# A change to a kernel

A Trainium2 kernel in Tile. Each change is traced through the code before it is run; then its result is given, and at the end why.

## The inputs

From the reference program:

~~~python
D_MODEL = 2048
BATCH = 1
SEQ = 512
DEPTH = 1
DEC_BATCH = 1
DEC_SEQ = 64
PAST_LEN = 256
CHUNK = 64
D_MIX = D_MODEL
D_RWKV = D_MIX // 2
D_S5 = D_MIX - D_RWKV
HEAD_SIZE = 64
N_HEADS = D_RWKV // HEAD_SIZE
DECAY_LORA = 64
AAA_LORA = 64
GATE_LORA = 160
N_SHIFT = 3 * D_RWKV + DECAY_LORA + AAA_LORA + GATE_LORA
N_IN = N_SHIFT + D_S5
S5_GROUP = 16
S5_GROUPS = D_S5 // S5_GROUP
S5_STATE = 64
D_FF = -(-8 * D_MODEL // (3 * 256)) * 256
ALPHA = (2 * DEPTH) ** 0.25
BETA = (8 * DEPTH) ** -0.25
LN_EPS = 1e-5
GN_EPS = 64e-5
kernel_name = 'rwkv7_s5_hymba_streaming_step'
_first_inputs = setup_inputs
~~~

The reference program's inputs, by name, type and shape:

~~~text
x_prompt: float32 [1, 512, 2048]
x_sample: float32 [1, 64, 2048]
cache_shift: float32 [1, 1, 1, 3360]
state_wkv: float32 [1, 1, 16, 64, 64]
state_s5_re: float32 [1, 1, 64, 64]
state_s5_im: float32 [1, 1, 64, 64]
ln_in_g: float32 [2048]
ln_in_b: float32 [2048]
w_in: float32 [1, 2048, 4384]
mu_shift: float32 [1, 3360]
w0: float32 [1, 1024]
w_lora_up: float32 [1, 64, 1024]
a0: float32 [1, 1024]
a_lora_up: float32 [1, 64, 1024]
g_lora_up: float32 [1, 160, 1024]
k_k: float32 [1, 1024]
k_a: float32 [1, 1024]
r_k: float32 [1, 16, 64]
gn_g: float32 [1, 1024]
gn_b: float32 [1, 1024]
s5_a_re: float32 [1, 64, 64]
s5_a_im: float32 [1, 64, 64]
s5_log_dt: float32 [1, 64]
s5_b_re: float32 [1, 64, 64, 16]
s5_b_im: float32 [1, 64, 64, 16]
s5_c_re: float32 [1, 64, 16, 64]
s5_c_im: float32 [1, 64, 16, 64]
s5_d: float32 [1, 64, 16]
glu_w: float32 [1, 1024, 1024]
glu_b: float32 [1, 1024]
w_out: float32 [1, 2048, 2048]
ln1_g: float32 [1, 2048]
ln1_b: float32 [1, 2048]
ffn_w1: float32 [1, 2048, 5632]
ffn_w3: float32 [1, 2048, 5632]
ffn_w2: float32 [1, 5632, 2048]
ln2_g: float32 [1, 2048]
ln2_b: float32 [1, 2048]
~~~

## The kernel

This version passes the check below. Parts that the changes do not touch are left out, as marked.

~~~python
import math
from contextlib import ExitStack
import concourse.bass as bass
import concourse.tile as tile
from concourse import mybir
from concourse._compat import with_exitstack
F32 = mybir.dt.float32
F32R = mybir.dt.float32r
I32 = mybir.dt.int32
AF = mybir.ActivationFunctionType
ALU = mybir.AluOpType
AX = mybir.AxisListType
PSUM = bass.MemoryType.PSUM
DRAM = bass.MemoryType.DRAM
P = 128
D = 2048
KT = 16
NT = 576
HF = 288
NCH = 9
C = 64
NSH = 3360
DFF = 5632
NG = 72
ALPHA = 2.0 ** 0.25
GN_EPS = 64e-5
LN_EPS = 1e-5
DEC = math.exp(-0.5)
_CONSTS = {}
# ... lines 30 to 46 left out
HC = C // 2
NCONST = 3 * P + HC + 3 * C + 2
@with_exitstack
def tile_hybrid_step(ctx: ExitStack, tc: tile.TileContext, a, o, dbg=None):
    nc = tc.nc
    dbg = dbg or {}
    V = nc.vector
    S = nc.scalar
    T = nc.tensor
    G = nc.gpsimd
    cst = ctx.enter_context(tc.tile_pool(name="cst", bufs=1))
    drp = ctx.enter_context(tc.tile_pool(name="drp", bufs=1, space=DRAM))
    big = ctx.enter_context(tc.tile_pool(name="big", bufs=4))
    wraw = ctx.enter_context(tc.tile_pool(name="wraw", bufs=3))
    wsp = ctx.enter_context(tc.tile_pool(name="wsp", bufs=3))
    tp2 = ctx.enter_context(tc.tile_pool(name="tp2", bufs=3))
    cons = cst.tile([P, NCONST], F32, name="cons")
# ... lines 64 to 70 left out
    def dump(name, ap):
        if name in dbg:
            nc.sync.dma_start(dbg[name], ap)
    def dump_at(name, ap, *idx):
        if name in dbg:
            nc.sync.dma_start(dbg[name][idx], ap)
    def bc(ap, n):
        return ap.unsqueeze(len(ap.shape)).broadcast_to([*ap.shape, n])
    def bcm(ap, n):
        return ap.unsqueeze(1).broadcast_to([ap.shape[0], n, *ap.shape[1:]])
    def h2(ap):
        return ap.rearrange("p (a b) -> p a b", a=2)
    def tt(out, x, y, op):
        V.tensor_tensor(out, x, y, op)
    def stt(out, x, s, y, op0, op1):
        V.scalar_tensor_tensor(out, x, s, y, op0, op1)
    def rsqrt(pool, xe, eps=None):
        shp = list(xe.shape)
        if eps is not None:
            x, xe = xe, pool.tile(shp, F32, tag="rs_x", name="rs_x")
            V.tensor_scalar(xe, x, eps, None, ALU.add)
        y = pool.tile(shp, F32, tag="rs_y", name="rs_y")
        t1 = pool.tile(shp, F32, tag="rs_t", name="rs_t")
# ... lines 94 to 102 left out
    def mm(out, w, x, **kw):
        T.matmul(out, w, x, **kw)
        m, n = w.shape[-1], x.free_size() if hasattr(x, "free_size") else math.prod(x.shape[1:])
        if w.dtype == F32R:
            Clock.t += max(n / 2.4 + 3, m * 0.81)
        else:
            Clock.t += 2 * max(n / 1.2 + 3, m * 0.83, 27) * (1 if m == P else 0.75)
    def tr(out, x, i_):
        T.transpose(out, x, i_)
        Clock.t += max(x.shape[-1], x.shape[0]) * 0.85
    def flip(out, in_, q):
        mm(out, in_, ident[q, q], start=True, stop=True, skip_group_check=True)
# ... lines 115 to 118 left out
    pd = psA.enter_context(tc.tile_pool(name="pd", bufs=2, space=PSUM))
    psr = psA.enter_context(tc.tile_pool(name="psr", bufs=1, space=PSUM))
    def small(tag):
        return psr.tile([P, 512], F32, tag=tag, name=tag)
    def t2_(nm):
        return tp2.tile([P, NT], F32, tag="t", name=nm)
    def flat(name):
        ap = a[name]
        pat = {1: "n -> n", 2: "o n -> (o n)", 3: "o n k -> (o n k)", 4: "o p q n -> (o p q n)"}[len(ap.shape)]
        return ap if len(ap.shape) == 1 else ap.rearrange(pat)
    real = {"mu": "mu_shift", "cache": "cache_shift", "s5_d": "s5_d"}
    def load_vecs(group, gi, pool):
        n = sum(k for _, k in group)
        nat = pool.tile([n, P], F32, name=f"nat{gi}")
        r0 = 0
# ... lines 134 to 143 left out
        pv = cst.tile([P, n], F32, name=f"pv{gi}")
        V.tensor_copy(pv, pt[:, :n])
        r0 = 0
# ... lines 147 to 149 left out
    xh = [big.tile([P, 8, NT], F32R, tag="big", name=f"xh{i}") for i in range(2)]
    xl = [big.tile([P, 8, NT], F32R, tag="big", name=f"xl{i}") for i in range(2)]
    x0d = drp.tile([D, NT], F32, name="x0d")
    od = drp.tile([D // 2, NT], F32, name="od")
    ud = drp.tile([D // 2, 8, NG], F32, name="ud")
    yd = drp.tile([D // 2, 8, NG], F32, name="yd")
    zd = drp.tile([D // 2, NT], F32, name="zd")
    rtd = [drp.tile([P, 32, NG], F32, name=f"rtd{i}") for i in range(2)]
    rkd = drp.tile([D // 2 * 3, NT], F32, name="rkd")
    bvd = drp.tile([D // 2, NT], F32, name="bvd")
    lwd = drp.tile([3, D // 2, NT], F32, name="lwd")
    md = [drp.tile([2, NCH, C, C], F32, name=f"md{i}") for i in range(2)]
    td = [drp.tile([2, NCH, C, C], F32, name=f"td{i}") for i in range(2)]
    kd = drp.tile([D // 2, 8, P], F32, name="kd")
    rk = ExitStack()
    rc = rk.enter_context(tc.tile_pool(name="rc", bufs=1))
    shp = rk.enter_context(tc.tile_pool(name="shp", bufs=1))
    pbp = rk.enter_context(tc.tile_pool(name="pbp", bufs=1))
    lrx = ExitStack()
    lr = lrx.enter_context(tc.tile_pool(name="lr", bufs=1, side="right"))
    with tc.tile_pool(name="lnp", bufs=1) as lnp, tc.tile_pool(name="lns", bufs=2) as lns, \
            tc.tile_pool(name="lnx", bufs=16) as lnx:
        xs = []
        toks = [(a["x_prompt"][0, 128 * i:128 * i + 128, :], 128) for i in range(4)] + [(a["x_sample"][0], 64)]
        for i, (src, n) in enumerate(toks):
            xt = lnp.tile([n, D], F32, name=f"xt{i}")
# ... lines 176 to 180 left out
        mv = lns.tile([P, 5, 2], F32, name="mv")
        V.memset(mv[:, 4, :], 1.0)
        def moments(i):
            xt, n = xs[i]
            st = lns.tile([n, 4, 6], F32, name="st")
            for q in range(4):
                V.bn_stats(st[:, q, :], xt[:, 512 * q:512 * q + 512])
            V.bn_aggr(mv[:n, i, :], st)
        def scale(i0, i1):
            rs = rsqrt(lns, mv[:, i0:i1, 1], LN_EPS)
            nb = lns.tile([P, i1 - i0], F32, name="nb")
            stt(nb, mv[:, i0:i1, 0], -1.0, rs, ALU.mult, ALU.mult)
            for i in range(i0, i1):
                (xt, n), j = xs[i], i - i0
                if i:
                    V.tensor_scalar(xt, xt, mv[:n, i, 0:1], rs[:n, j:j + 1], ALU.subtract, ALU.mult)
                else:
                    S.activation(xt, xt, AF.Identity, bias=nb[:n, j:j + 1], scale=rs[:n, j:j + 1])
        late = []
        def turn_in(k, i0, i1):
# ... lines 201 to 205 left out
            x = lnx.tile([P, 320], F32, tag="x", name="x")[:, :t1 - t0]
# ... lines 207 to 231 left out
    dp = cst.tile([P, 80], F32, name="dp")
# ... lines 233 to 244 left out
    def load4(src):
        raw = wraw.tile([P, 512], F32, tag="raw", name="raw")
        nc.sync.dma_start(raw.rearrange("p (k c) -> p k c", c=P), src.rearrange("(k p) c -> p k c", p=P))
        wh = wsp.tile([P, 512], F32R, tag="wh", name="wh")
        wl = wsp.tile([P, 512], F32R, tag="wl", name="wl")
        S.copy(wh, raw)
        tt(wl, raw, wh.bitcast(F32), ALU.subtract)
        return [(wh[:, P * k:P * k + P], wl[:, P * k:P * k + P]) for k in range(4)]
    def gmm3(ps, ws, xhk, xlk, first, last):
        for h in range(2):
            n = 0
            for w, xh_, xl_ in zip(ws, xhk, xlk):
                for wp_, xp in ((w[0], xh_), (w[0], xl_), (w[1], xh_)):
                    mm(ps[h], wp_, xp[:, h * HF:(h + 1) * HF], start=first and n == 0, stop=last and n == 11)
                    n += 1
                    if n % 4 == 0:
                        yield 0
    def halves(tag="pb"):
        return [pd.tile([P, 512], F32, tag=tag, name=tag)[:, :HF] for _ in range(2)]
    def gproj(src, col, xhs, xls):
        ps = halves()
        n4 = 2 * len(xhs)
        for q in range(n4):
            with tc.high_priority(offset=Clock.lead):
                ws = load4(src[q * 512:(q + 1) * 512, col:col + P])
            yield from gmm3(ps, ws, [xhs[q // 2][:, (q % 2) * 4 + k, :] for k in range(4)],
                            [xls[q // 2][:, (q % 2) * 4 + k, :] for k in range(4)], q == 0, q == n4 - 1)
        return ps
    def run(g):
        while True:
            try:
                next(g)
            except StopIteration as e:
                return e.value
    def proj(*args):
        return run(gproj(*args))
    def projs(srcs, xhs, xls):
        ps = [halves() for _ in srcs]
        n4 = 2 * len(xhs)
        for q in range(n4):
            for (src, col), p_ in zip(srcs, ps):
                with tc.high_priority(offset=Clock.lead):
                    ws = load4(src[q * 512:(q + 1) * 512, col:col + P])
                run(gmm3(p_, ws, [xhs[q // 2][:, (q % 2) * 4 + k, :] for k in range(4)],
                         [xls[q // 2][:, (q % 2) * 4 + k, :] for k in range(4)], q == 0, q == n4 - 1))
        return ps
    def hs(ap):
        return [ap[:, :HF], ap[:, HF:NT]]
    w_in = a["w_in"][0]
    nsh = rc.tile([P, 2, 27], F32, name="nsh")
    def gshifted(col, i):
        ps = yield from gproj(w_in, col, xh, xl)
        pb = pbp.tile([P, NT + 1], F32, tag="pbuf", name="pbuf")
        V.memset(pb[:, 0:1], 0.0)
        for d_, p_ in zip(hs(pb[:, 1:]), ps):
            S.copy(d_, p_)
        out = shp.tile([P, NT], F32, tag="psh", name="psh")
# ... lines 302 to 304 left out
        fix = pbp.tile([P, 1], F32, tag="fix", name="fix")
# ... lines 306 to 309 left out
    def shifted(*args):
        return run(gshifted(*args))
    def u_tile(bt):
        ps = proj(w_in, NSH + bt * P, xh, xl)
        ut = t2_("ut").rearrange("p (j n) -> p j n", j=8)
        for h in range(2):
            S.copy(ut[:, ::-1, 36 * h:36 * h + 36].rearrange("p j n -> p n j"),
                   ps[h].rearrange("p (n j) -> p n j", j=8))
        nc.sync.dma_start(ud[bt * P:(bt + 1) * P], ut)
# ... lines 319 to 321 left out
    s5c = s5x.enter_context(tc.tile_pool(name="s5c", bufs=1))
    s5p = s5x.enter_context(tc.tile_pool(name="s5p", bufs=8))
    rtp = ExitStack()
    rtb = rtp.enter_context(tc.tile_pool(name="rtb", bufs=1))
    def t5_(nm):
        return s5p.tile([P, NT], F32, tag="t5", name=nm)
    if True:
        M = 32
        natre = rtb.tile([32, 7, P], F32, name="natre")
        for i, nm in enumerate(("s5_a_re", "s5_a_im", "state_s5_re", "state_s5_im")):
            nc.sync.dma_start(natre[:, i, :], (a[nm][0] if i < 2 else a[nm][0, 0]).rearrange("(m e) p -> m (e p)", e=2))
        ld = s5c.tile([32, 2], F32, name="ld")
        nc.sync.dma_start(ld, a["s5_log_dt"][0].rearrange("(m e) -> m e", e=2))
        V.tensor_copy(natre[:, 4, :].rearrange("m (e p) -> m e p", e=2), bc(ld, 64))
        for i, nm in enumerate(("state_s5_re", "state_s5_im")):
# ... lines 337 to 340 left out
        sp = s5c.tile([P, 7, M], F32, name="sp")
# ... lines 342 to 344 left out
        def tmp(name, n=M):
            return rtb.tile([P, n], F32, tag=name, name=name)
        MAGIC = 12582912.0
# ... lines 348 to 370 left out
        rho = s5c.tile([P, M], F32, name="rho")
# ... lines 372 to 378 left out
        c1 = 6.28125
        c2 = 1.9350051879882812e-03
# ... lines 381 to 385 left out
        r2 = tmp("r2")
# ... lines 387 to 398 left out
        ure = s5c.tile([P, M], F32, name="ure")
        uim = s5c.tile([P, M], F32, name="uim")
# ... lines 401 to 407 left out
            def v(t):
                if len(sh) == 1:
                    return t
                if len(sh) == 2:
                    return t.rearrange("p (a b) -> p a b", a=sh[0])
                return t.rearrange("p (a b c) -> p a b c", a=sh[0], b=sh[1])
# ... lines 414 to 420 left out
        def renorm(re, im):
            m1, m2 = tmp("m1"), tmp("m2")
            tt(m1, re, re, ALU.mult)
            tt(m2, im, im, ALU.mult)
            tt(m1, m1, m2, ALU.add)
            V.tensor_scalar(m1, m1, -0.5, 1.5, ALU.mult, ALU.add)
            tt(re, re, m1, ALU.mult)
            tt(im, im, m1, ALU.mult)
        pwre = s5c.tile([P, 9, M], F32, name="pwre")
        pwim = s5c.tile([P, 9, M], F32, name="pwim")
# ... lines 431 to 444 left out
        rtre = rtb.tile([P, M, NG], F32, name="rtre")
        rtim = rtb.tile([P, M, NG], F32, name="rtim")
# ... lines 447 to 465 left out
        t2 = tmp("t2")
# ... lines 467 to 475 left out
        fre = s5c.tile([P, M], F32, name="fre")
        fim = s5c.tile([P, M], F32, name="fim")
# ... lines 478 to 480 left out
        lh = s5c.tile([P, 2, M], F32, name="lh")
        cmul(lh[:, 0], lh[:, 1], pwre[:, 8, :], pwim[:, 8, :], h0re, h0im, M)
        hfin = s5c.tile([P, 2, 2, M], F32, name="hfin")
        bre = t5_("bre")[:, :512].rearrange("p (m k) -> p m k", k=16)
        bim = t5_("bim")[:, :512].rearrange("p (m k) -> p m k", k=16)
        for t_, nm in ((bre, "s5_b_re"), (bim, "s5_b_im")):
            for e in range(2):
                nc.sync.dma_start(t_[64 * e:64 * e + 64], a[nm][0, e::2].rearrange("m p k -> p m k"))
        bbre = s5c.tile([P, M, 16], F32, name="bbre")
        bbim = s5c.tile([P, M, 16], F32, name="bbim")
        cmul(bbre, bbim, bre, bim, bc(fre, 16), bc(fim, 16), 512)
        ct = s5c.tile([P, 2, 2, M, 16], F32, name="ct")
        pws = s5c.tile([P, 2, 2, 9, M], F32, name="pws")
# ... lines 494 to 512 left out
        s5w = s5x.enter_context(tc.tile_pool(name="s5w", bufs=2))
        def matrices(bt):
# ... lines 515 to 517 left out
            cl = s5w.tile([P, 2, 4, 9, 16], F32, name="cl")
# ... lines 519 to 528 left out
            bqt = s5w.tile([P, 2, 4, P], F32, name="bqt")
# ... lines 530 to 534 left out
            bd = s5w.tile([P, 2, 4, 2, 16], F32, name="bd", bufs=1)
# ... lines 536 to 545 left out
            ks = s5w.tile([P, 240], F32, name="ks", bufs=1)
# ... lines 547 to 551 left out
            tp = s5w.tile([P, 8, P], F32, name="tp")
# ... lines 553 to 555 left out
        def pair(nm):
            return t5_(nm).rearrange("p (i m n) -> p i m n", i=2, m=4)
        def states(bt, cl, bqt, tp):
            ms = slice(4 * bt, 4 * bt + 4)
            u8 = s5w.tile([P, 8, NG], F32, name="u8")
# ... lines 561 to 584 left out
            xs_ = s5w.tile([P, 2, 4, NG + 1], F32, name="xs")
# ... lines 586 to 609 left out
    ldc, lrt, sgh, sgl, sgb = (lr.tile([P, NT], F32R, name=nm) for nm in ("ldc", "lrt", "sgh", "sgl", "sgb"))
    lo_, hi_ = slice(0, 64), slice(64, 128)
    s_ = shifted(3072, 24)
# ... lines 613 to 617 left out
    for i, col in enumerate((3200, NSH - P)):
        s_ = shifted(col, 25 + i)
        S.activation(s_, s_, AF.Tanh, scale=0.5)
# ... lines 621 to 630 left out
    QS = (slice(0, 64), slice(64, 128))
    def lora(pairs, tag):
        for h in range(2):
            ps = small(tag)[:, :HF]
            for i, (w_, x_) in enumerate(pairs):
                mm(ps, w_, x_[:, h * HF:(h + 1) * HF], start=i == 0, stop=i == len(pairs) - 1)
            yield slice(h * HF, (h + 1) * HF), ps
    def lowrank(hp):
        h1, fs = slice(hp, hp + 1), hp * P
        raw = lr.tile([P, 4, P], F32, tag="raw", name="raw")
# ... lines 641 to 646 left out
        uh = lr.tile([P, 4, P], F32R, tag="uh", name="uh")
        ul = lr.tile([P, 3, P], F32R, tag="ul", name="ul")
# ... lines 649 to 663 left out
    def grkv(i, hp):
        t_ = yield from gshifted(1024 * i + hp * P, 8 * i + hp)
        nc.sync.dma_start(rkd[1024 * i + hp * P:1024 * i + hp * P + P, :], t_)
    def jn(ap):
        return ap.rearrange("p (n j) -> p j n", j=8)
    def gelu(i):
        yt, u_ = t2_("ta"), t2_("tb")
        nc.sync.dma_start(yt, yd[i * P:(i + 1) * P].rearrange("p j n -> p (j n)"))
        nc.sync.dma_start(u_, ud[i * P:(i + 1) * P].rearrange("p j n -> p (j n)"))
        ytv = yt.rearrange("p (j n) -> p j n", j=8)
        stt(ytv, u_.rearrange("p (j n) -> p j n", j=8)[:, ::-1, :], par["s5_d"][:, i:i + 1], ytv, ALU.mult, ALU.add)
        z = t2_("tc")
        S.activation(jn(z), ytv, AF.Gelu_apprx_tanh)
        nc.sync.dma_start(zd[i * P:(i + 1) * P], z)
# ... lines 678 to 695 left out
    for i, nm in enumerate(("s5re_p", "s5im_p", "s5re_s", "s5im_s")):
# ... lines 697 to 700 left out
    xp_ = rk.enter_context(tc.tile_pool(name="xp", bufs=1))
    wp = rk.enter_context(tc.tile_pool(name="wp", bufs=5))
    r1 = rk.enter_context(tc.tile_pool(name="r1", bufs=1))
    r2 = rk.enter_context(tc.tile_pool(name="r2", bufs=2))
    r3 = rk.enter_context(tc.tile_pool(name="r3", bufs=3))
# ... lines 706 to 711 left out
    def cv(ap):
        return ap.rearrange("p (c t) -> p c t", t=C)
    def wt(name):
        return wp.tile([P, NT], F32, tag="w", name=name)
    class Weave:
        def __init__(self, *streams):
            self.streams = [[g, Clock.t, None] for g in streams]
            self.marks = {}
        def mark(self, name, after=0.0):
            self.marks[name] = Clock.t + after
# ... lines 722 to 740 left out
    class Pair:
        def __init__(self, hp):
            self.hp, self.h1 = hp, slice(hp, hp + 1)
        def prep(self):
            hp, h1, fs = self.hp, self.h1, self.hp * P
            def ld(nm, src):
                t_ = xp_.tile([P, NT], F32, tag=nm, name=nm)
                nc.sync.dma_start(t_, src[fs:fs + P])
                return t_
# ... lines 750 to 752 left out
            self.sn = r1.tile([P, C], F32, tag="sn", name="sn")
# ... lines 754 to 756 left out
            B = wt("B")
# ... lines 758 to 768 left out
            nm = r1.tile([P, 5, 2], F32, tag="nm", name="nm")
            nmw = [wt("nmw")[:, :4 * P].rearrange("p (b h f) -> p b h f", h=2, f=C),
                   r1.tile([C, 1, 2, C], F32, tag="nmw", name="nmw1")]
# ... lines 772 to 789 left out
            L = wt("L")
# ... lines 791 to 798 left out
            self.dc = dc = r3.tile([P, NCH], F32, tag="dc", name="dc")
            S.copy(dc, cv(De)[:, :, C - 1])
            self.AR = AR = r3.tile([P, 2, NCH, 2, C], F32, tag="AR", name="AR")
# ... lines 802 to 807 left out
            self.v = r1.tile([P, C + NT], F32, tag="xv", name="xv")
# ... lines 809 to 811 left out
            self.KB = KB = r1.tile([P, NCH, 2, C], F32, tag="KB", name="KB")
# ... lines 813 to 823 left out
        def scores(self):
            AR, KB = self.AR, self.KB
            self.M = M = r2.tile([P, NCH, C], F32, tag="M", name="M")
            self.Q = Q = r3.tile([P, NCH, C], F32, tag="Q", name="Q")
# ... lines 828 to 844 left out
        def flips(self):
            KB, k = self.KB, 0
            self.BK = BK = r2.tile([P, 2, NCH, C], F32, tag="BK", name="BK")
            self.SV = SV = r2.tile([P, 2, NCH, C], F32, tag="SV", name="SV")
# ... lines 849 to 877 left out
        def blocks(self):
            mt, tb = md[self.hp % 2], td[self.hp % 2]
            nl = 8 * NCH
            mb = r1.tile([nl, 16, 16], F32, tag="mb", name="mb")
            ib = r1.tile([nl, 16, 16], F32, tag="ib", name="ib")
            tmp_ = r1.tile([nl, 64], F32, tag="tmpb", name="tmpb")
# ... lines 884 to 898 left out
            self.Tt = Tt = r2.tile([P, NCH, C], F32, tag="Tt", name="Tt")
            for h in range(2):
                nc.sync.dma_start(Tt[QS[h]], tb[h].rearrange("c t s -> t c s"))
        def levels(self):
            M, Tt = self.M, self.Tt
            Gt = r1.tile([P, NCH, C], F32, tag="Gt", name="Gt")
            F_ = r1.tile([P, NCH, HC], F32, tag="F", name="F")
            V.transpose(Gt.rearrange(fl), Tt.rearrange(fl))
            kw = dict(start=True, stop=True, skip_group_check=True)
            def ev(ap):
                return ap.rearrange("p c (k i b) -> p c k i b", i=2, b=16)[:, :, :, 0, :]
            def evk(ap):
                return ap.rearrange("p (k i b) -> p k i b", i=2, b=16)[:, :, 0, :]
            W = NCH * HC
# ... lines 913 to 945 left out
            BK, Q = self.BK, self.Q
# ... lines 947 to 960 left out
        def chain(self):
            AR, SV, BK, Q, dc = self.AR, self.SV, self.BK, self.Q, self.dc
            kw = dict(skip_group_check=True)
            fin = r2.tile([P, 2, C], F32, tag="fin", name="fin")
            y8 = r1.tile([P, C], F32, tag="y8", name="y8s")
            for c in (8, *range(8)):
# ... lines 967 to 975 left out
                sd = r2.tile([P, C], F32, tag="sd", name="sd")
# ... lines 977 to 992 left out
            self.yc = yc = r1.tile([P, 5, P], F32, tag="yc", name="yc")
# ... lines 994 to 999 left out
        def out(self):
            h1, fs, yc = self.h1, self.hp * P, self.yc
            gbv = r1.tile([P, NT], F32, tag="gbv", name="gbv")
# ... lines 1003 to 1011 left out
            st = r1.tile([P, 10, 6], F32, tag="gst", name="gst")
            mv = r1.tile([P, 10, 2], F32, tag="gmv", name="gmv")
# ... lines 1014 to 1018 left out
            nb = r1.tile([P, 10], F32, tag="gnb", name="gnb")
# ... lines 1020 to 1040 left out
            gbv = r1.tile([P, NT], F32, tag="gbv", name="gbv")
# ... lines 1042 to 1046 left out
    def dense():
# ... lines 1048 to 1051 left out
        zh, zl, o5h, o5l = (big.tile([P, 8, NT], F32R, tag="big", name=nm) for nm in ("zh", "zl", "o5h", "o5l"))
# ... lines 1053 to 1067 left out
        acc.extend(big.tile([P, 2, 8, HF], F32, tag="big", name=f"acc{i}") for i in range(2))
# ... lines 1069 to 1074 left out
    def hot(g, n):
        while True:
            with tc.high_priority(offset=n):
                try:
                    w = next(g)
                except StopIteration:
                    return
            yield w
    pairs = [Pair(hp) for hp in range(8)]
    def first():
        for p in pairs:
            yield f"prep{p.hp}"
            yield from p.scores()
            yield f"chain{p.hp - 2}"
            yield from p.flips()
            wv.mark(f"free{p.hp}")
            yield f"levels{p.hp - 2}"
            p.blocks()
            wv.mark(f"blocks{p.hp}", 19000)
    def zeroth():
        for p in pairs:
            yield f"rkv{p.hp}"
            yield from p.prep()
    def second():
        for p in pairs:
            yield f"blocks{p.hp}"
            yield from hot(p.levels(), 300)
            wv.mark(f"levels{p.hp}")
            wv.mark(f"ready{p.hp}", 1500)
    def third():
        for p in pairs:
            yield f"ready{p.hp}"
            yield from hot(p.chain(), 300)
            wv.mark(f"chain{p.hp}")
            wv.mark(f"out{p.hp}", 4000)
            yield f"outs{p.hp - 1}"
    def fourth():
        for p in pairs:
            yield f"out{p.hp}"
            yield from p.out()
            wv.mark(f"outs{p.hp}")
# ... lines 1116 to 1127 left out
    nso = rc.tile([54, P], F32, name="nso")
    V.tensor_copy(nso, pns[:54, :P])
    for s_i, nm in enumerate(("shift_p", "shift_s")):
# ... lines 1131 to 1134 left out
    big2 = ctx.enter_context(tc.tile_pool(name="big2", bufs=4))
    lnt = ctx.enter_context(tc.tile_pool(name="lnt", bufs=1))
    fraw = ctx.enter_context(tc.tile_pool(name="fraw", bufs=2))
    ones = lnt.tile([P, P], F32, name="ones")
    V.memset(ones, 1.0)
    onesD = lnt.tile([P, P], F32, name="onesD")
    V.memset(onesD, 1.0 / P)
    def w5(nm):
        return lnt.tile([P, NT], F32, tag="w5", name=nm, bufs=5)
    class Stats:
        def __init__(self):
            self.n = 0
            self.c, self.sd, self.sq = (w5(nm) for nm in ("c", "sd", "sq"))
        def add(self, x):
            if self.n == 0:
                ps = halves()
                for h, (c_, p_) in enumerate(zip(hs(self.c), ps)):
                    T.matmul(p_, onesD, x[:, h], start=True, stop=True)
                    S.copy(c_, p_)
                tt(h2(self.sd), x, h2(self.c), ALU.subtract)
                S.activation(self.sq, self.sd, AF.Square)
            else:
                d, q = w5("d"), w5("q")
                tt(h2(d), x, h2(self.c), ALU.subtract)
                S.activation(q, d, AF.Square)
                tt(self.sd, self.sd, d, ALU.add)
                tt(self.sq, self.sq, q, ALU.add)
            self.n += 1
        def mean(self):
            m = w5("mean")
            for m_, p_, c_ in zip(hs(m), self.ps, hs(self.c)):
                stt(m_, p_, 1.0 / KT, c_, ALU.mult, ALU.add)
            return m
        def sums(self):
            pv = small("st")
            for j, x in enumerate((self.sd, self.sq)):
                for i in range(5):
                    n = min(P, NT - i * P)
                    T.matmul(pv[:n, 5 * j + i:5 * j + i + 1], x[:, i * P:i * P + n], onesD[:, 0:1], start=True,
                             stop=True, skip_group_check=True)
            self.ps = halves()
            for p_, s_ in zip(self.ps, hs(self.sd)):
                T.matmul(p_, onesD, s_, start=True, stop=True)
            return pv
        def rstd(self, pv):
            vr = lnt.tile([P, 10], F32, name="vr")
            V.memset(vr[:, :5], 0.0)
            V.memset(vr[:, 5:], 1.0)
            parts = ((slice(0, P), slice(0, 4), slice(5, 9)), (slice(0, 64), slice(4, 5), slice(9, 10)))
            for q_, i, j in parts:
                V.tensor_scalar(vr[q_, j], pv[q_, j], 1.0 / KT, LN_EPS, ALU.mult, ALU.add)
            for q_, i, j in parts:
                V.tensor_scalar(vr[q_, i], pv[q_, i], 1.0 / KT, None, ALU.mult)
            for q_, i, j in parts:
                tt(vr[q_, i], vr[q_, i], vr[q_, i], ALU.mult)
            tt(vr[:, :5], vr[:, 5:], vr[:, :5], ALU.subtract)
            rcol = rsqrt(lnt, vr[:, :5])
            rps = [small("sm")[:, :HF], small("fi")[:, :HF]]
            for i in range(5):
                n = min(P, NT - i * P)
                dg = lnt.tile([P, P], F32, tag="dg", name="dg", bufs=3)
                V.tensor_scalar(dg[:n, :n], ident[:n, :n], rcol[:n, i:i + 1], None, ALU.mult)
                j = i * P
                while j < i * P + n:
                    e = min(i * P + n, (j // HF + 1) * HF)
                    T.matmul(rps[j // HF][:, j % HF:j % HF + e - j], ones[:n], dg[:n, j - i * P:e - i * P],
                             start=True, stop=True, skip_group_check=True)
                    j = e
            return rps
    orh = big2.tile([P, 8, NT], F32R, tag="big2", name="orh")
    orl = big2.tile([P, 8, NT], F32R, tag="big2", name="orl")
    for i in range(8):
        t_ = t2_("tb")
        nc.sync.dma_start(t_, od[i * P:(i + 1) * P, :])
        S.copy(orh[:, i, :], t_)
        tt(orl[:, i, :], t_, orh[:, i, :].bitcast(F32), ALU.subtract)
    stats = Stats()
    for m in range(16):
        ps = proj(w_out, m * P, [orh], [orl])
        av = acc[m // 8][:, :, m % 8, :]
        for h, p_ in enumerate(ps):
            tt(av[:, h], p_, av[:, h], ALU.add)
        stats.add(av)
    x1d = drp.tile([D, NT], F32, name="x1d")
    gd = drp.tile([DFF, NT], F32, name="gd")
    pv = stats.sums()
    rps = stats.rstd(pv)
    mean = stats.mean()
    rstd = w5("rstd")
    for d_, p_ in zip(hs(rstd), rps):
        S.copy(d_, p_)
    def split(dst, ks, q):
        S.copy(dst[:, 0, ks], q)
        tt(dst[:, 1, ks], q, dst[:, 0, ks].bitcast(F32), ALU.subtract)
    xq = {}
    for n_, (p_, tg) in zip((1, 2, 5, 3, 6, 7, 4), ((big2, "big2"), (big2, "big2"), (big, "big"), (big, "big"),
                                                    (big2, "big2"), (big2, "big2"), (big, "big"))):
        if n_ != 4:
            xq[n_] = p_.tile([P, 2, 8, HF], F32R, tag=tg, name=f"xq{n_}")
    xq4 = [None]
    for kh in range(2):
        ks = slice(4 * kh, 4 * kh + 4)
        def norm(j, h):
            q = acc[j][:, h, ks]
            ts = slice(h * HF, (h + 1) * HF)
            tt(q, q, bcm(mean[:, ts], 4), ALU.subtract)
            tt(q, q, bcm(rstd[:, ts], 4), ALU.mult)
            for k in range(4):
                m = 8 * j + 4 * kh + k
                S.activation(q[:, k], q[:, k], AF.Identity, bias=par["ln1_b"][:, m:m + 1],
                             scale=par["ln1_g"][:, m:m + 1])
            r0 = (8 * j + 4 * kh) * P
            nc.sync.dma_start(x1d[r0:r0 + 4 * P, ts].rearrange("(k p) n -> p k n", p=P), q)
            return q
        b11 = norm(0, 0)
        split(xq[1], ks, b11)
        b21 = norm(1, 0)
        split(xq[2], ks, b21)
        b12 = norm(0, 1)
        tt(b11, b12, b11, ALU.subtract)
        split(xq[5], ks, b11)
        b22 = norm(1, 1)
        tt(b12, b22, b12, ALU.subtract)
        split(xq[3], ks, b22)
        tt(b22, b22, b11, ALU.subtract)
        split(xq[6], ks, b22)
        split(xq[7], ks, b12)
        tt(b21, b21, b22, ALU.subtract)
    xq[4] = big.tile([P, 2, 8, HF], F32R, tag="big", name="xq4")
# ... lines 1264 to 1268 left out
    pd = psB.enter_context(tc.tile_pool(name="pd2", bufs=8, space=PSUM))
    def bank(n=HF):
        return pd.tile([P, 512], F32, tag="pb", name="pb")[:, :n]
    def stationary(src, r1, r2, col, order):
        raw = fraw.tile([P, 8, 256], F32, tag="fr", name="fr")
        for i, r in enumerate((r1, r2)):
            nc.sync.dma_start(raw[:, 4 * i:4 * i + 4], src[r:r + 512, col:col + 256].rearrange("(k p) c -> p k c", p=P))
        blk = {(i, j): raw[:, 4 * j:4 * j + 4, i * P:i * P + P] for i in range(2) for j in range(2)}
        def s_(nm):
            return wraw.tile([P, 512], F32, tag="raw", name=nm).rearrange("p (k c) -> p k c", c=P)
        ops, out = {1: blk[0, 0], 2: blk[0, 1], 4: blk[1, 1]}, {}
        s1, s2, s3 = s_("s1"), s_("s2"), s_("s3")
        tt(s1, blk[1, 0], blk[1, 1], ALU.add)
        G.tensor_tensor(s3, blk[0, 0], blk[1, 0], ALU.subtract)
        tt(s2, s1, blk[0, 0], ALU.subtract)
        ops[5], ops[6], ops[7] = s1, s2, s3
        for n_ in order:
            if n_ == 3:
                ops[3] = blk[0, 1]
            x = ops[n_]
            wh = wsp.tile([P, 512], F32R, tag="wh", name="wh").rearrange("p (k c) -> p k c", c=P)
            wl = wsp.tile([P, 512], F32R, tag="wl", name="wl").rearrange("p (k c) -> p k c", c=P)
            S.copy(wh, x)
            tt(wl, x, wh.bitcast(F32), ALU.subtract)
            out[n_] = (wh, wl)
            if n_ == 2:
                G.tensor_tensor(blk[0, 1], blk[0, 1], s2, ALU.subtract)
        return out
    def product(ps, w, x, first, last):
        n = 0
        for k in range(4):
            for w_, x_ in ((w[0], x[0]), (w[0], x[1]), (w[1], x[0])):
                T.matmul(ps, w_[:, k], x_[:, k], start=first and n == 0, stop=last and n == 11)
                n += 1
    UP = (1, 2, 5, 6, 7, 3, 4)
    w1, w3, w2 = a["ffn_w1"][0], a["ffn_w3"][0], a["ffn_w2"][0]
    def up(src, col):
        ps = {n_: bank() for n_ in UP}
        for q in range(2):
            with tc.high_priority(offset=250):
                ws = stationary(src, 512 * q, 1024 + 512 * q, col, UP)
            for n_ in UP:
                x = xq[n_]
                product(ps[n_], ws[n_], [x[:, i, 4 * q:4 * q + 4] for i in range(2)], q == 0, q == 1)
        c = [t2_("c1"), t2_("c2")]
        e, f = hs(w5("e")), hs(w5("f"))
        S.copy(e[0], ps[1])
        tt(hs(c[0])[0], ps[2], e[0], ALU.add)
        tt(e[1], ps[6], e[0], ALU.add)
        tt(f[0], ps[5], e[1], ALU.add)
        tt(f[1], ps[7], e[1], ALU.add)
        tt(hs(c[1])[1], ps[5], f[1], ALU.add)
        tt(hs(c[0])[1], ps[3], f[0], ALU.add)
        tt(hs(c[1])[0], ps[4], f[1], ALU.add)
        return c
    for m in range(0, DFF // P, 2):
        sg = up(w1, m * P)
        for x in sg:
            S.activation(x, x, AF.Silu)
        for i, (x, y) in enumerate(zip(sg, up(w3, m * P))):
            G.tensor_tensor(y, x, y, ALU.mult)
            nc.sync.dma_start(gd[(m + i) * P:(m + i + 1) * P], y)
    DOWN = (1, 2, 6, 5, 7, 3, 4)
    NCK = 5
    place, room = [], []
    def operand():
        n = len(place)
        if n % 2 == 0:
            p_, tg = ((big, "big"), (big2, "big2"))[n // 2 % 2]
            room.append(p_.tile([P, 2, 2, 4, HF], F32R, tag=tg, name="gq"))
        place.append(room[-1][:, n % 2])
        return place[-1]
    def moving(ck):
        g = big2.tile([P, 2, 2, 4, HF], F32, tag="big2", name="g")
        for j in range(2):
            r0 = (8 * ck + 4 * j) * P
            for h in range(2):
                nc.sync.dma_start(g[:, j, h], gd[r0:r0 + 4 * P, h * HF:h * HF + HF].rearrange("(k p) n -> p k n", p=P))
        b = {(j, h): g[:, j, h] for j in range(2) for h in range(2)}
        out = {}
        def sp(n_, q):
            out[n_] = operand()
            S.copy(out[n_][:, 0], q)
            tt(out[n_][:, 1], q, out[n_][:, 0].bitcast(F32), ALU.subtract)
        sp(1, b[0, 0])
        sp(2, b[1, 0])
        tt(b[0, 0], b[0, 1], b[0, 0], ALU.subtract)
        t2 = t2_("t2"), t2_("t2")
        t2 = [x for t_ in t2 for x in hs(t_)]
        for k in range(4):
            G.tensor_tensor(t2[k], b[1, 1][:, k], b[0, 0][:, k], ALU.subtract)
        out[6] = operand()
        for k in range(4):
            S.copy(out[6][:, 0, k], t2[k])
            tt(out[6][:, 1, k], t2[k], out[6][:, 0, k].bitcast(F32), ALU.subtract)
            G.tensor_tensor(b[1, 0][:, k], b[1, 0][:, k], t2[k], ALU.subtract)
        sp(5, b[0, 0])
        tt(b[0, 1], b[1, 1], b[0, 1], ALU.subtract)
        sp(7, b[0, 1])
        sp(3, b[1, 1])
        sp(4, b[1, 0])
        return out
    acc = [big.tile([P, 8, NT], F32, tag="big", name=f"acd{i}") for i in range(2)]
    for i in range(2):
        nc.sync.dma_start(acc[i], x1d[1024 * i:1024 * i + 1024].rearrange("(k p) n -> p k n", p=P))
    def fold(d_, ps, ck):
        if ck == 0:
            stt(d_, d_, ALPHA, ps, ALU.mult, ALU.add)
        else:
            tt(d_, ps, d_, ALU.add)
    for ck in range(NCK):
        with tc.high_priority(offset=600):
            gq = moving(ck)
        for m in range(0, 16, 2):
            with tc.high_priority(offset=250):
                ws = stationary(w2, 1024 * ck, 1024 * ck + 512, m * P, DOWN)
            c1, c2 = (hs(acc[m // 8][:, m % 8 + i]) for i in range(2))
            pa, pb_, pc = bank(), bank(), bank()
            e, f = hs(w5("e")), hs(w5("f"))
            for n_ in DOWN:
                ps, first, last = {1: (pa, True, False), 2: (pb_, True, True), 6: (pa, False, False), 5: (pc, True, False),
                                   7: (pa, False, False), 3: (pc, False, True), 4: (pa, False, True)}[n_]
                x = gq[n_]
                n = 0
                for k in range(4):
                    for w_, x_ in ((ws[n_][0], x[:, 0]), (ws[n_][0], x[:, 1]), (ws[n_][1], x[:, 0])):
                        T.matmul(ps, w_[:, k], x_[:, k], start=first and n == 0, stop=n == 11, skip_group_check=True)
                        n += 1
                if n_ == 1:
                    S.copy(e[0], pa)
                elif n_ == 2:
                    fold(c1[0], pb_, ck)
                    G.tensor_tensor(c1[0], c1[0], e[0], ALU.add)
                elif n_ == 6:
                    S.copy(e[1], pa)
                elif n_ == 5:
                    fold(c2[1], pc, ck)
                elif n_ == 7:
                    S.copy(f[0], pa)
                    G.tensor_tensor(c2[1], c2[1], f[0], ALU.add)
                elif n_ == 3:
                    fold(c1[1], pc, ck)
                    G.tensor_tensor(c1[1], c1[1], e[1], ALU.add)
                else:
                    fold(c2[0], pa, ck)
    NB = 4
    r0 = 8 * NCK * P
    gs = big.tile([P, 2, NB, NT], F32R, tag="big", name="gs")
    gh, gl = gs[:, 0], gs[:, 1]
    for k in range(NB):
        t_ = t2_("gt")
        nc.sync.dma_start(t_, gd[r0 + k * P:r0 + (k + 1) * P])
        S.copy(gh[:, k], t_)
        tt(gl[:, k], t_, gh[:, k].bitcast(F32), ALU.subtract)
    def down(m, ws, c_):
        ps = bank(c_.stop - c_.start)
        n = 0
        for k in range(NB):
            for w_, x_ in ((ws[k][0], gh), (ws[k][0], gl), (ws[k][1], gh)):
                T.matmul(ps, w_, x_[:, k, c_], start=n == 0, stop=n == 3 * NB - 1)
                n += 1
        d_ = acc[m // 8][:, m % 8, c_]
        tt(d_, ps, d_, ALU.add)
    def turn(m, tiles):
        for i in tiles:
            n = min(P, NT - i * P)
            pt = bank(512)
            for k in range(4):
                T.transpose(pt[:n, k * P:(k + 1) * P], acc[m // 8][:, m % 8 + k, i * P:i * P + n], ident)
            y = yt[i][:n, m * P:(m + 4) * P]
            S.copy(y, pt[:n])
            V.bn_stats(st2[:n, i, m // 4, :], y)
    def norm2(tiles):
# ... lines 1442 to 1446 left out
        for i in tiles:
            n = min(P, NT - i * P)
            dst = o["y_p"][0, P * i:P * i + P, :] if i < 4 else o["y_s"][0]
            for c_ in (slice(0, D // 2), slice(D // 2, D)):
                y = yt[i][:n, c_]
                stt(y, y, mv2[:n, i, 0:1], gb[:n, 0, c_], ALU.subtract, ALU.mult)
                stt(y, y, rs[:n, i - tiles[0]:i - tiles[0] + 1], gb[:n, 1, c_], ALU.mult, ALU.add)
                nc.sync.dma_start(dst[:, c_], y)
    st2 = lnt.tile([P, 5, 4, 6], F32, name="st2")
    mv2 = lnt.tile([P, 5, 2], F32, name="mv2")
    V.memset(mv2, 1.0)
    gb = big2.tile([P, 2, D], F32, tag="big2", name="gb")
    for i, nm in enumerate(("ln2_g", "ln2_b")):
        nc.sync.dma_start(gb[:, i], a[nm][0].partition_broadcast(P))
    yt = [t_[:, i] for t_ in (big2.tile([P, 2, D], F32, tag="big2", name="yt0"),
                              big2.tile([P, 2, D], F32, tag="big2", name="yt1"),
                              big2.tile([P, 2, D], F32, tag="big2", name="yt2")) for i in range(2)][1:]
    for toks, tiles in ((slice(256, NT), (2, 3, 4)), (slice(0, 256), (0, 1))):
        for m in range(16):
            with tc.high_priority(offset=Clock.lead):
                ws = load4(w2[r0:r0 + NB * P, m * P:(m + 1) * P])
            down(m, ws, toks)
            if m % 4 == 3:
                turn(m - 3, tiles)
        norm2(tiles)
    psB.close()
_INS = ['x_prompt', 'x_sample', 'cache_shift', 'state_wkv', 'state_s5_re', 'state_s5_im', 'ln_in_g', 'ln_in_b',
# ... lines 1474 to 1476 left out
_OUTS = [("y_p", (1, 512, 2048)), ("y_s", (1, 64, 2048)), ("shift_p", (1, 1, 1, NSH)), ("wkv_p", (1, 1, 16, 64, 64)),
         ("s5re_p", (1, 1, 64, 64)), ("s5im_p", (1, 1, 64, 64)), ("shift_s", (1, 1, 1, NSH)),
         ("wkv_s", (1, 1, 16, 64, 64)), ("s5re_s", (1, 1, 64, 64)), ("s5im_s", (1, 1, 64, 64))]
def kernel(**inputs):
# ... lines 1481 to 1485 left out
    for name in _INS + ["const"]:
        x = _const_arrays() if name == "const" else _np.ascontiguousarray(inputs[name])
        arrays[f"in_{name}_dram"] = x
        a[name] = nc.dram_tensor(f"in_{name}_dram", x.shape, mybir.dt.from_np(x.dtype), kind="ExternalInput").ap()
    for name, shape in _OUTS:
        o[name] = nc.dram_tensor(f"out_{name}_dram", shape, F32, kind="ExternalOutput").ap()
# ... lines 1492 to 1496 left out
~~~

## The check

Each version is built for the chip and then run in the instruction-level simulator with its race detector on. The run must end, and the outputs must be finite and agree with the reference within bounds. A version can fail by a data race, a semaphore race, a deadlock, NaN or inf, wrong values, a read of memory that it has not written, or a refusal by the build. The simulator fills memory that was never written with NaN and refuses most reads of bytes that still belong to an earlier tile. Tile gives a tile its slot at its first write; tiles of one tag take their slots in the order in which the code first writes them, while other ready work may be reordered; a deadlock over slots is found when the kernel is built.

## Change 1, to the kernel above

~~~diff
--- before.py
+++ after.py
@@ -1216,7 +1216,8 @@
             tt(av[:, h], p_, av[:, h], ALU.add)
         stats.add(av)
     x1d = drp.tile([D, NT], F32, name="x1d")
-    gd = drp.tile([DFF, NT], F32, name="gd")
+    gd = drp.tile([4 * P, NT], F32, name="gd")
+    gp = drp.tile([20, 8, P, HF], F32, name="gp")
     pv = stats.sums()
     rps = stats.rstd(pv)
     mean = stats.mean()
@@ -1251,15 +1252,15 @@
         b21 = norm(1, 0)
         split(xq[2], ks, b21)
         b12 = norm(0, 1)
-        tt(b11, b12, b11, ALU.subtract)
+        tt(b11, b11, b12, ALU.subtract)
         split(xq[5], ks, b11)
         b22 = norm(1, 1)
         tt(b12, b22, b12, ALU.subtract)
         split(xq[3], ks, b22)
-        tt(b22, b22, b11, ALU.subtract)
+        stt(b22, b11, -1.0, b22, ALU.mult, ALU.subtract)
         split(xq[6], ks, b22)
         split(xq[7], ks, b12)
-        tt(b21, b21, b22, ALU.subtract)
+        stt(b21, b22, -1.0, b21, ALU.mult, ALU.subtract)
     xq[4] = big.tile([P, 2, 8, HF], F32R, tag="big", name="xq4")
     for kh in range(2):
         ks = slice(4 * kh, 4 * kh + 4)
@@ -1269,30 +1270,32 @@
     pd = psB.enter_context(tc.tile_pool(name="pd2", bufs=8, space=PSUM))
     def bank(n=HF):
         return pd.tile([P, 512], F32, tag="pb", name="pb")[:, :n]
-    def stationary(src, r1, r2, col, order):
-        raw = fraw.tile([P, 8, 256], F32, tag="fr", name="fr")
-        for i, r in enumerate((r1, r2)):
-            nc.sync.dma_start(raw[:, 4 * i:4 * i + 4], src[r:r + 512, col:col + 256].rearrange("(k p) c -> p k c", p=P))
-        blk = {(i, j): raw[:, 4 * j:4 * j + 4, i * P:i * P + P] for i in range(2) for j in range(2)}
-        def s_(nm):
-            return wraw.tile([P, 512], F32, tag="raw", name=nm).rearrange("p (k c) -> p k c", c=P)
-        ops, out = {1: blk[0, 0], 2: blk[0, 1], 4: blk[1, 1]}, {}
-        s1, s2, s3 = s_("s1"), s_("s2"), s_("s3")
-        tt(s1, blk[1, 0], blk[1, 1], ALU.add)
-        G.tensor_tensor(s3, blk[0, 0], blk[1, 0], ALU.subtract)
-        tt(s2, s1, blk[0, 0], ALU.subtract)
-        ops[5], ops[6], ops[7] = s1, s2, s3
+    def stationary(halves, col, order):
+        def rows(i, j, n=1):
+            return halves[j][:, :, col + i * P:col + (i + n) * P]
+        def t_(nm):
+            return fraw.tile([P, 4, P], F32, tag=nm, name=nm)
+        a11, s1, s3 = t_("a11"), t_("s1"), t_("s3")
+        a2 = fraw.tile([P, 4, 2 * P], F32, tag="a2", name="a2")
+        nc.sync.dma_start(a11, rows(0, 0))
+        nc.sync.dma_start(s1, rows(1, 0))
+        nc.sync.dma_start(s3, rows(0, 0))
+        nc.gpsimd.dma_start(s1, rows(1, 1), accum_op=ALU.add)
+        nc.gpsimd.dma_start(s3, rows(1, 0), accum_op=ALU.add)
+        nc.sync.dma_start(a2, rows(0, 1, 2))
+        a12, a22 = a2[:, :, :P], a2[:, :, P:]
+        s2 = fraw.tile([P, 4, P], F32, tag="s2", name="s2", bufs=1)
+        ops, out = {1: a11, 2: a12, 3: a12, 4: a22, 5: s1, 6: s2, 7: s3}, {}
         for n_ in order:
-            if n_ == 3:
-                ops[3] = blk[0, 1]
+            if n_ == 6:
+                tt(s2, s1, a11, ALU.add)
+                tt(a12, a12, s2, ALU.add)
             x = ops[n_]
             wh = wsp.tile([P, 512], F32R, tag="wh", name="wh").rearrange("p (k c) -> p k c", c=P)
             wl = wsp.tile([P, 512], F32R, tag="wl", name="wl").rearrange("p (k c) -> p k c", c=P)
             S.copy(wh, x)
             tt(wl, x, wh.bitcast(F32), ALU.subtract)
             out[n_] = (wh, wl)
-            if n_ == 2:
-                G.tensor_tensor(blk[0, 1], blk[0, 1], s2, ALU.subtract)
         return out
     def product(ps, w, x, first, last):
         n = 0
@@ -1306,7 +1309,8 @@
         ps = {n_: bank() for n_ in UP}
         for q in range(2):
             with tc.high_priority(offset=250):
-                ws = stationary(src, 512 * q, 1024 + 512 * q, col, UP)
+                ws = stationary([src[r:r + 512].rearrange("(k p) c -> p k c", p=P) for r in (512 * q, 1024 + 512 * q)],
+                                col, UP)
             for n_ in UP:
                 x = xq[n_]
                 product(ps[n_], ws[n_], [x[:, i, 4 * q:4 * q + 4] for i in range(2)], q == 0, q == 1)
@@ -1321,13 +1325,27 @@
         tt(hs(c[0])[1], ps[3], f[0], ALU.add)
         tt(hs(c[1])[0], ps[4], f[1], ALU.add)
         return c
-    for m in range(0, DFF // P, 2):
-        sg = up(w1, m * P)
-        for x in sg:
-            S.activation(x, x, AF.Silu)
-        for i, (x, y) in enumerate(zip(sg, up(w3, m * P))):
-            G.tensor_tensor(y, x, y, ALU.mult)
-            nc.sync.dma_start(gd[(m + i) * P:(m + i + 1) * P], y)
+    for i in range(DFF // P // 2):
+        sg = up(w1, 2 * i * P)
+        for x, sign in zip(sg, (1.0, -1.0)):
+            S.activation(x, x, AF.Silu, scale=sign)
+        g = up(w3, 2 * i * P)
+        tt(g[0], sg[0], g[0], ALU.mult)
+        stt(g[1], g[1], -1.0, sg[1], ALU.mult, ALU.mult)
+        if i >= 20:
+            for k in range(2):
+                r0 = (2 * (i - 20) + k) * P
+                nc.sync.dma_start(gd[r0:r0 + P], g[k])
+            continue
+        (b11, b12), (b21, b22) = hs(g[0]), hs(g[1])
+        n1, t3 = hs(w5("n1"))
+        n2, n4 = hs(w5("n2"))
+        tt(n1, b11, b12, ALU.subtract)
+        tt(t3, b22, b12, ALU.subtract)
+        stt(n2, n1, -1.0, b22, ALU.mult, ALU.subtract)
+        stt(n4, n2, -1.0, b21, ALU.mult, ALU.subtract)
+        for n_, x in ((1, b11), (2, b21), (3, b22), (4, n4), (5, n1), (6, n2), (7, t3)):
+            nc.sync.dma_start(gp[i, n_], x)
     DOWN = (1, 2, 6, 5, 7, 3, 4)
     NCK = 5
     place, room = [], []
@@ -1338,50 +1356,30 @@
             room.append(p_.tile([P, 2, 2, 4, HF], F32R, tag=tg, name="gq"))
         place.append(room[-1][:, n % 2])
         return place[-1]
+    stg = big2.tile([P, 4, 4, HF], F32, tag="big2", name="stg")
     def moving(ck):
-        g = big2.tile([P, 2, 2, 4, HF], F32, tag="big2", name="g")
-        for j in range(2):
-            r0 = (8 * ck + 4 * j) * P
-            for h in range(2):
-                nc.sync.dma_start(g[:, j, h], gd[r0:r0 + 4 * P, h * HF:h * HF + HF].rearrange("(k p) n -> p k n", p=P))
-        b = {(j, h): g[:, j, h] for j in range(2) for h in range(2)}
         out = {}
-        def sp(n_, q):
+        for n_ in DOWN:
+            q = stg[:, len(place) % 4]
+            nc.sync.dma_start(q, gp[4 * ck:4 * ck + 4, n_].rearrange("k p n -> p k n"))
             out[n_] = operand()
             S.copy(out[n_][:, 0], q)
             tt(out[n_][:, 1], q, out[n_][:, 0].bitcast(F32), ALU.subtract)
-        sp(1, b[0, 0])
-        sp(2, b[1, 0])
-        tt(b[0, 0], b[0, 1], b[0, 0], ALU.subtract)
-        t2 = t2_("t2"), t2_("t2")
-        t2 = [x for t_ in t2 for x in hs(t_)]
-        for k in range(4):
-            G.tensor_tensor(t2[k], b[1, 1][:, k], b[0, 0][:, k], ALU.subtract)
-        out[6] = operand()
-        for k in range(4):
-            S.copy(out[6][:, 0, k], t2[k])
-            tt(out[6][:, 1, k], t2[k], out[6][:, 0, k].bitcast(F32), ALU.subtract)
-            G.tensor_tensor(b[1, 0][:, k], b[1, 0][:, k], t2[k], ALU.subtract)
-        sp(5, b[0, 0])
-        tt(b[0, 1], b[1, 1], b[0, 1], ALU.subtract)
-        sp(7, b[0, 1])
-        sp(3, b[1, 1])
-        sp(4, b[1, 0])
         return out
     acc = [big.tile([P, 8, NT], F32, tag="big", name=f"acd{i}") for i in range(2)]
     for i in range(2):
         nc.sync.dma_start(acc[i], x1d[1024 * i:1024 * i + 1024].rearrange("(k p) n -> p k n", p=P))
-    def fold(d_, ps, ck):
+    def fold(d_, ps, ck, op):
         if ck == 0:
-            stt(d_, d_, ALPHA, ps, ALU.mult, ALU.add)
+            stt(d_, d_, ALPHA, ps, ALU.mult, op)
         else:
-            tt(d_, ps, d_, ALU.add)
+            tt(d_, d_, ps, op)
     for ck in range(NCK):
         with tc.high_priority(offset=600):
             gq = moving(ck)
         for m in range(0, 16, 2):
             with tc.high_priority(offset=250):
-                ws = stationary(w2, 1024 * ck, 1024 * ck + 512, m * P, DOWN)
+                ws = stationary(w2[1024 * ck:1024 * ck + 1024].rearrange("(k t p) c -> t p k c", t=2, p=P), m * P, DOWN)
             c1, c2 = (hs(acc[m // 8][:, m % 8 + i]) for i in range(2))
             pa, pb_, pc = bank(), bank(), bank()
             e, f = hs(w5("e")), hs(w5("f"))
@@ -1397,27 +1395,27 @@
                 if n_ == 1:
                     S.copy(e[0], pa)
                 elif n_ == 2:
-                    fold(c1[0], pb_, ck)
+                    fold(c1[0], pb_, ck, ALU.add)
                     G.tensor_tensor(c1[0], c1[0], e[0], ALU.add)
                 elif n_ == 6:
                     S.copy(e[1], pa)
                 elif n_ == 5:
-                    fold(c2[1], pc, ck)
+                    fold(c2[1], pc, ck, ALU.subtract)
                 elif n_ == 7:
                     S.copy(f[0], pa)
-                    G.tensor_tensor(c2[1], c2[1], f[0], ALU.add)
+                    G.tensor_tensor(c2[1], c2[1], f[0], ALU.subtract)
                 elif n_ == 3:
-                    fold(c1[1], pc, ck)
+                    fold(c1[1], pc, ck, ALU.add)
                     G.tensor_tensor(c1[1], c1[1], e[1], ALU.add)
                 else:
-                    fold(c2[0], pa, ck)
+                    fold(c2[0], pa, ck, ALU.subtract)
     NB = 4
     r0 = 8 * NCK * P
     gs = big.tile([P, 2, NB, NT], F32R, tag="big", name="gs")
     gh, gl = gs[:, 0], gs[:, 1]
     for k in range(NB):
         t_ = t2_("gt")
-        nc.sync.dma_start(t_, gd[r0 + k * P:r0 + (k + 1) * P])
+        nc.sync.dma_start(t_, gd[k * P:(k + 1) * P])
         S.copy(gh[:, k], t_)
         tt(gl[:, k], t_, gh[:, k].bitcast(F32), ALU.subtract)
     def down(m, ws, c_):
~~~

### Trace

1. The hunks, in order.
- DRAM: `gd` shrinks to `[4 * P, NT]`; `gp` `[20, 8, P, HF]` is new.
- Norm loop: operands 5, 6 and 4 change sign.
- `stationary`: tag `fr` and three `raw` tiles go. `fraw` gets tags `a11`, `s1`, `s3`, `a2` and a single-buffered `s2`; two accumulating DMAs are issued from gpsimd.
- `up`: passes a list of two row views.
- Gate loop: signs, `n1`/`n2` in tag `w5`, stores to `gp` and `gd`.
- `moving`: `stg` in tag `big2` replaces `g`, `t2` and the subtractions.
- `fold` takes `op`; `w2` is viewed as `(k t p)`; `c2` is subtracted.
- The tail reads `gd[k * P:(k + 1) * P]`.

2. Is the sign algebra right? `s1` = A21+A22, `s3` = A11+A21, `s2` = A11+A21+A22, changed `a12` = A12+s2. Negating the second block row gives the old S1 = -s1, S2 = -s2, S3 = s3, S4 = A12+s2. The moving side has operand 5 = B11-B12 = -T1, and operand 6 = -n1-B22 = -T2. Operand 7 is B22-B12 and operand 4 is T2-B21. All seven products equal those of the old scheme with row 2 negated.

3. In `up`, `c[1]` is therefore the negative of the wanted block. `S.activation(x, x, AF.Silu, scale=sign)` applies -1 before the function, as the Trainium skill's page on ScalarE gives `func(scale * in + bias)`. `stt(g[1], g[1], -1.0, sg[1], ALU.mult, ALU.mult)` restores the other factor.

4. In the down loop, `c2[1]` loses P5 and then U3, and `c2[0]` loses the whole of `pa`; `c1` still adds. At `ck == 0`, `stt(d_, d_, ALPHA, ps, ALU.mult, op)` yields ALPHA*d minus ps. The sign closes. VectorE reads one PSUM operand in each `fold`, and the G operations touch SBUF only.

5. Do the contraction rows agree? `(k t p) c -> t p k c` gives row tile 8ck+2k+j. `gp[i]` holds tiles 2i and 2i+1, and `moving` reads i = 4ck+k. For ck=0, k=0: tiles 0, 1. For ck=2, k=1: i=9, tiles 18, 19 against 16+2+j. For ck=4, k=3: i=19, tiles 38, 39. Equal throughout. i=20, 21 write `gd` rows 0 to 511, matched by the tail and by `w2` from row 5120.

6. Is each new tile written before it is read? `gp[i, n_]` receives n_ 1 to 7 for i 0 to 19; plane 0 is never read. `s2` is written at `n_ == 6`, before its split, in both orders. `a12` is split for operand 2 before `tt(a12, a12, s2, ALU.add)`, and for operand 3 after it.

7. Could `nc.gpsimd.dma_start(s1, rows(1, 1), accum_op=ALU.add)` overtake the sync store into `s1`? The Trainium skill's DMA page demands a semaphore wait between such DMAs and restricts accumulation to SWDGE. The issuer is gpsimd, source and destination are fp32, and both DMAs write the same tile, so Tile emits the wait on the full count. The split of `s1` depends on the accumulate in the same way.

8. Slots. Tag `t` has 3 buffers: two `sg` and two `g`. The second `g` tile needs the slot of `sg[0]`, freed by `tt(g[0], sg[0], g[0], ALU.mult)`. That needs only `c[0]`, whose second half can be issued while the first write of `c[1]` waits. Moving this multiply from G to V leaves that chain without a cycle. Tag `w5`: `n1` and `n2` follow `e`, `f`, `e`, `f`; the oldest pair is dead by the time `n2` needs a slot.

9. Tags `big` and `big2`. Operands 7ck to 7ck+6 fill rooms as follows: ck=0 rooms 0 to 3, ck=1 rooms 3 to 6, ck=2 rooms 7 to 10, ck=3 rooms 10 to 13, ck=4 rooms 14 to 17. At most two rooms of a chunk lie in `big`, beside `acd0` and `acd1`, and two in `big2`, beside `stg`. Room 4 waits for room 0, last read in ck=0. `stg` is reused by region `len(place) % 4`, inside one tracked tile, and ends after ck=4, before `yt0` needs the fourth slot. No cycle.

10. Does the larger `fraw` fit? Old: 8*256*4 = 8192, twice, 16384 bytes. New: `a11`, `s1`, `s3` at 2048 each, twice = 12288; `a2` 4096 twice = 8192; `s2` 2048 once. Total 22528, growth 6144. All pools entered in `ctx` are open together at the end:
- `big` 4 x 18432 = 73728; `big2` 4 x 18432 = 73728
- `wraw` 3 x 2048 = 6144; `wsp` 2 x 3 x 2048 = 12288; `tp2` 3 x 2304 = 6912
- subtotal 172800; with `fraw` 195328.

11. `lnt`: `ones` and `onesD` 1024, `w5` 5 x 2304 = 11520, `dg` 1536, `vr` 40, `rs_y` and `rs_t` 40, `st2` 480, `mv2` 40; that is 14680 and brings 210008. `cst`: `cons` has 384+32+192+2 = 610 columns, 2440 bytes, and `dp` 320, giving 212768 without padding and without the `pv` tiles.

12. The Trainium skill's SBUF page gives 224 KiB less a 16 KiB descriptor scratch, about 208 KiB, or 212992 bytes. That leaves 224 bytes, or 56 columns, for `pv`. The vectors named in printed code are `s5_d` (8 columns), `ln1_g` and `ln1_b` (32), and `mu` and `cache`, at least 27 each for 3360 elements. That is 94 columns or more, 376 bytes: at least 213144, some 152 bytes over. Padding each tile to 32 bytes, the `rs_x` of a call with `eps`, and the remaining vectors only add. `load_vecs`, `norm2` and part of `rsqrt` are left out, so the exact excess is open, but unseen tiles cannot lower it. `kernel` is partly left out as well; a different scratch size there would move the limit.

13. The same sum before the change is 6144 less, at least 207000, which fits. The removed `s1`, `s2`, `s3` tiles do not shrink `wraw`, because `load4` still uses tag `raw` with 3 buffers. Replacing `g` by `stg` does not shrink `big2`, whose 4 slots stay 18432 bytes each. Nothing offsets the growth.

14. Weighing. The algebra, tile indices, DMA ordering and slot chains close. The space sum passes the usable size by a few hundred bytes, and allocation precedes any run, so this would be met first and on every schedule. The forecast is a build refusal for lack of SBUF, with doubt remaining because the margin is thin and the usable size is stated as approximate. If it fits, the riskiest access is the accumulate into `s1`, closed by the tracked write to the same tile.

Verdict before the run: the build refuses it (chance of passing: 27 in 100).

### Result

The version was refused by the build.

~~~text
ValueError: Not enough space for pool "fraw" with 22 kb per partition, max_allocated=0 in MemoryType.SB. There was 21.1875 kb per partition left
  Pool allocated at kernel.py:1137
  line 1491, in kernel: tile_hybrid_step(tc, a, o)
~~~

## Trying a fix

Steps 10 to 12 found it: `fraw` asks 22 kb, step 10's 22528 bytes, against 21.1875 kb left, so 832 bytes must go. `s2` can use tag `raw` of `wraw`, already sized for three such tiles, leaving every other buffer count alone.

~~~diff
--- before.py
+++ after.py
@@ -1285,5 +1285,5 @@
         nc.sync.dma_start(a2, rows(0, 1, 2))
         a12, a22 = a2[:, :, :P], a2[:, :, P:]
-        s2 = fraw.tile([P, 4, P], F32, tag="s2", name="s2", bufs=1)
+        s2 = wraw.tile([P, 512], F32, tag="raw", name="s2").rearrange("p (k c) -> p k c", c=P)
         ops, out = {1: a11, 2: a12, 3: a12, 4: a22, 5: s1, 6: s2, 7: s3}, {}
         for n_ in order:
~~~

`fraw` falls to 12288 + 8192 = 20480 bytes, 20 kb, under 21.1875 kb, and `wraw` does not grow. Each `s2` dies with its split and the add into `a12`; the tail's `load4` tiles follow it in the tag, so no slot cycle appears. The remaining risk is a fault that the refusal hid, chiefly in the accumulating DMAs or the left-out lines; the algebra and the tile order close, so a pass is likely. Chance of passing: 84 in 100.

The patched version passed the check.

The run bears out the arithmetic: with `s2` in tag `raw`, `fraw` fits, and no fault hidden behind the refusal showed in the simulator; the patched version was not run on a chip. The patch cures the fault for the check. It gives up only the slot of `s2`'s own, which now takes turns in three shared ones. Single-buffering `s1` or `s3` would also free 2048 bytes, at the cost of that tile's overlap.

## Why change 1 failed

The deciding rule is that a pool's tags, each multiplied by its buffers, must fit what the other open pools leave per partition. It comes from the message; the Trainium skill's SBUF page gives the budget of about 208 KiB. Before the change the single tag `fr` kept the pool 6144 bytes smaller, and the `raw` slots, which `load4` needs anyway, held `s1`, `s2` and `s3`.

On a chip. The build refuses this version, so no program exists and nothing reaches a chip.

The trace in hindsight. The forecast was right, and steps 10 to 12 decided it. The bound in step 12, 152 bytes over, holds as a lower bound. The message's shortfall is 832 bytes, so the tiles and padding not counted come to 680 bytes, if the limit is 212992.

Step 12 rested partly on the left-out `load_vecs`, `norm2` and `rsqrt`, and on the stated scratch size; the refusal settles whether the pools fit. Step 7 took Tile's ordering of the two accumulating DMAs as given. The refused version could not run, but the patched version keeps those DMAs, the signs, the `gp` layout and `stg`, and it passed the check.

To carry over. When a change adds, splits or enlarges pool tags or raises a buffer count, multiply each tag's bytes by its buffers and add all pools open at once against the SBUF budget. Here a single-buffered 2048-byte tile was enough to overrun it, while a slot of an existing tag of the same size cost nothing.
